# A change to a kernel

A Trainium2 kernel in Tile for eight cores. Each change is traced through the code before it is run; then its result is given, and at the end why.

## The inputs

From the reference program:

~~~python
D_MODEL = 1024
BATCH = 1
SEQ = 512
DEPTH = 2
N_MIXERS = 2
N_META = 16
N_HEADS = 8
HEAD_DIM = D_MODEL // (2 * N_HEADS)
V_DIM = 2 * HEAD_DIM
CONV_WIDTH = 3
CONV_GROUPS = 8
D_FF = 4 * D_MODEL
Q_BLOCK = 128
RMS_EPS = 1e-6
N_ATTN_LAYERS = (DEPTH + 1) // 2
N_CONV_LAYERS = DEPTH // 2
DEPTH_2 = 1
CHUNK = 64
D_MIX = D_MODEL
D_POOL = D_MIX // 2
POOL_WINDOWS = (2, 4, 8, 16)
N_POOL_GROUPS = len(POOL_WINDOWS)
POOL_GROUP = D_POOL // N_POOL_GROUPS
D_RWKV = D_MIX - D_POOL
RWKV_HEAD = 64
N_RWKV_HEADS = D_RWKV // RWKV_HEAD
DECAY_LORA = 64
AAA_LORA = 64
D_SHIFT = 3 * D_RWKV + DECAY_LORA + AAA_LORA
D_IN = 2 * D_POOL + D_SHIFT + D_RWKV
NORM_EPS = 1e-6
GN_EPS = 64e-5
_drawn_inputs = setup_float32
def setup_float32(seed=0):
    out = dict(first_inputs(seed))
    for name, value in second_inputs(seed + 1).items():
        if name != "x":
            out[name + "_2"] = value
    return out
def setup_float32(seed=0):
    import zlib
    import numpy as np
    out = dict(_drawn_inputs(seed))
    spreads = {}
    factors = {'pool_scale_2': 7.931,
     'a0_2': 6.386,
     'k_k_2': 21.71,
     'k_a_2': 3.415,
     'gn_gain_2': 6.109,
     'gn_bias_2': 28.195}
    for name, (base, spread) in spreads.items():
        noise = np.random.default_rng([zlib.crc32(name.encode()), seed]).standard_normal(out[name].shape)
        drawn = base * np.exp(spread * noise) if base else spread * noise
        out[name] = __import__('jax').numpy.asarray(drawn.astype(out[name].dtype))
    for name, factor in factors.items():
        out[name] = (out[name] * factor).astype(out[name].dtype)
    return out
def setup_inputs():
    return {k: jnp.asarray(v).astype(jnp.bfloat16) for k, v in setup_float32(0).items()}
~~~

## The kernel

This version passes the check below. Parts that the changes do not touch are left out, as marked.

~~~python
import math
import concourse.bass as bass
from concourse import mybir
from concourse.masks import make_identity
BF = mybir.dt.bfloat16
F32 = mybir.dt.float32
U8 = mybir.dt.uint8
AF = mybir.ActivationFunctionType
OP = mybir.AluOpType
AXL = mybir.AxisListType
GROUPS = [list(range(8))]
EPS = 1e-6
GN_EPS = 64e-5
CDEC = math.exp(-0.5)
_ALL = ("core_a", "core_b", "hbm")
def input_shard_spec():
    return {
        "w_up": (None, None, _ALL),
        "w_down": (None, _ALL, None),
    }
def kernel(tc, ins, outs):
    nc = tc.nc
    V, S, G, T, SY = nc.vector, nc.scalar, nc.gpsimd, nc.tensor, nc.sync
    pid = nc.partition_id()
    def after(bi, dep):
        tc.add_manual_dep(bi.ins, dep.ins.name, mybir.DependencyInfo(mybir.DependencyClass.Sync, mybir.DependencyReason.DATA), reason="load gate")
    def bc(ap, shape, axis):
        return ap.unsqueeze(axis).to_broadcast(shape)
    S.preload_act_table_set("natural_log_exp_and_others")
    def nosync(bi, dep):
        tc.add_manual_dep(bi.ins, dep.ins.name, mybir.DependencyInfo(mybir.DependencyClass.NoSync, mybir.DependencyReason.DATA), reason="order")
    def rsq(out, in_, eps, scale=1.0, tmp=None, bias2=None):
        tmp = out if tmp is None else tmp
        n = out.shape[0]
        a = S.activation(out=tmp, in_=in_, func=AF.Ln, bias=eps[0:n], scale=scale)
        if bias2 is None:
            b = S.activation(out=out, in_=tmp, func=AF.Exp, scale=-0.5)
        else:
            b = S.activation(out=out, in_=tmp, func=AF.Exp, scale=-0.5, bias=bias2[0:n])
        return a, b
    with tc.sbuf_pool(name="wts", bufs=1) as W, tc.sbuf_pool(name="per", bufs=1) as P, tc.sbuf_pool(name="rot", bufs=2) as R2:
        win_cm = tc.sbuf_pool(name="win", bufs=1)
        WI = win_cm.__enter__()
        w_in1 = WI.tile([128, 8, 3072], BF, name="w_in1")
        warm = P.tile([128, 128], BF, name="warm")
        V.memset(warm[:], 0.0)
        xt = P.tile([128, 4, 1024], BF, name="xt", tag="ev")
        xts = [xt[:, t, :] for t in range(4)]
        for t in range(4):
            SY.dma_start(out=xts[t], in_=ins["x"][0, t * 128:(t + 1) * 128, :])
        xm = P.tile([16, 1024], BF, name="xm")
        S.dma_start(out=xm[:], in_=ins["meta_tokens"][:, :])
        wq = P.tile([128, 8, 3, 128], BF, name="wq", tag="dcv")
        for j in range(3):
            SY.dma_start(out=wq[:, :, j, :], in_=ins["w_in"][0, :, bass.ds(pid * 128 + j * 1024, 128)].rearrange("(k p) c -> p k c", p=128))
        vrow = P.tile([128, 128], BF, name="vrow")
        G.memset(vrow[:], 0.0)
        vrow2 = P.tile([128, 128], BF, name="vrow2")
        G.memset(vrow2[:], 0.0)
        S.dma_start(out=vrow[0:64, :], in_=ins["norm_g"].rearrange("l j (k p) -> (l j k) p", p=128))
        S.dma_start(out=vrow[104:105, :], in_=ins["subln_g"][:, :])
        lv = P.tile([128, 256], BF, name="lv")
        S.dma_start(out=lv[:], in_=ins["lambda_params"][0].rearrange("a b -> (a b)").partition_broadcast(128))
        def late_vectors(mm):
            after(SY.dma_start(out=vrow2[80:104, :], in_=ins["conv_w"][0].rearrange("j (k p) -> (j k) p", p=128)), mm)
            after(SY.dma_start(out=vrow2[64:72, :], in_=ins["norm_gain_2"][0].rearrange("(k p) -> k p", p=128)), mm)
            after(SY.dma_start(out=vrow2[72:80, :], in_=ins["final_gain_2"].rearrange("(k p) -> k p", p=128)), mm)
            mu = ins["shift_mu_2"][0]
            after(SY.dma_start(out=vrow2[105:106, :].rearrange("o (a b) -> o a b", a=2), in_=mu[0:1024].rearrange("(a b) -> a b", a=2)[:, bass.ds(pid * 64, 64)].unsqueeze(0)), mm)
            after(SY.dma_start(out=vrow2[106:107, 0:64], in_=mu[bass.ds(pid * 64 + 1024, 64)].unsqueeze(0)), mm)
            after(SY.dma_start(out=vrow2[107:108, :], in_=mu[1536:1664].unsqueeze(0)), mm)
            for i, nm in enumerate(["w0_2", "a0_2", "k_k_2", "k_a_2", "r_k_2", "gn_gain_2", "gn_bias_2"]):
                if nm == "r_k_2":
                    src = ins[nm][0].rearrange("h n -> (h n)")[bass.ds(pid * 64, 64)]
                else:
                    src = ins[nm][0, bass.ds(pid * 64, 64)]
                after(SY.dma_start(out=vrow2[108 + i:109 + i, :].rearrange("o (a b) -> o a b", a=2), in_=src.unsqueeze(0).to_broadcast([2, 64]).unsqueeze(0)), mm)
            after(SY.dma_start(out=vrow2[115:116, 0:64], in_=ins["pool_scale_2"][0, bass.ds(pid * 64, 64)].unsqueeze(0)), mm)
        epsc = P.tile([128, 4], F32, name="epsc")
        G.memset(epsc[:, 0:1], EPS)
        G.memset(epsc[:, 1:2], GN_EPS)
        G.memset(epsc[:, 2:3], 10 * math.log(2.0))
        G.memset(epsc[:, 3:4], 0.0)
        eps1, epsg, ln10, zero1 = epsc[:, 0:1], epsc[:, 1:2], epsc[:, 2:3], epsc[:, 3:4]
        ident = P.tile([128, 128], BF, name="ident")
        make_identity(nc, ident[:])
        onesD = P.tile([128, 128], BF, name="onesD")
        G.memset(onesD[:], 1.0 / 1024)
        ones128 = P.tile([128, 128], BF, name="ones128")
        G.memset(ones128[:], 1.0 / 128)
        slt = P.tile([128, 8], F32, name="slt")
        for h in range(8):
            G.memset(slt[:, h:h + 1], 8.0 * 2.0 ** -(h + 1))
        slope = P.tile([128, 1], F32, name="slope")
        V.tensor_copy(slope[:], slt[:, bass.ds(pid, 1)])
        bt_i = P.tile([128, 528], F32, name="bt_i", tag="part0")
        G.iota(bt_i[:], pattern=[[1, 528]], base=-400, channel_multiplier=-1, allow_small_or_imprecise_dtypes=True)
        bt = P.tile([128, 528], F32, name="bt", tag="part1")
        hold = []
        bti = V.tensor_scalar(out=bt[:], in0=bt_i[:], scalar1=slope[:], scalar2=None, op0=OP.mult)
        B8 = P.tile([128, 528], F32, name="B8", tag="part2")
        G.affine_select(out=B8[:], in_=bt[:], compare_op=OP.is_ge, fill=-1e30, base=400, pattern=[[-1, 528]], channel_multiplier=1)
        B8m = P.tile([2, 16], F32, name="B8m")
        bmi = P.tile([2, 16], F32, name="bmi")
        G.iota(bmi[:], pattern=[[1, 16]], base=-14, channel_multiplier=-1, allow_small_or_imprecise_dtypes=True)
        bmt = P.tile([2, 16], F32, name="bmt")
        bmti = V.tensor_scalar(out=bmt[:], in0=bmi[:], scalar1=slope[0:2], scalar2=None, op0=OP.mult)
        lastm = G.affine_select(out=B8m[:], in_=bmt[:], compare_op=OP.is_ge, fill=-1e30, base=14, pattern=[[-1, 16]], channel_multiplier=1)
        def load_sq(src, name, **kw):
            w = W.tile([128, 8, 1024], BF, name=name, tag="wo", bufs=2)
            return w
        hres = P.tile([128, 8, 66], F32, name="hres")
        halo = nc.dram_tensor("halo_rows", [8, 2, 1024], BF)
        nosync(G.dma_start(out=halo[0], in_=ins["meta_tokens"][14:16, :]), lastm)
        nosync(G.dma_start(out=halo[1:8], in_=ins["x"][0, 0:448, :].rearrange("(j t) d -> j t d", t=64)[:, 62:64, :]), lastm)
        xo = P.tile([66, 1024], BF, name="xo", tag="maT")
        nosync(G.dma_start(out=xo[2:66, :], in_=ins["x"][0, bass.ds(pid * 64, 64), :]), lastm)
        G.dma_start(out=xo[0:2, :], in_=halo[bass.ds(pid, 1)].rearrange("o t d -> (o t) d"))
        w_out0 = W.tile([128, 8, 1024], BF, name="w_out0", tag="wo", bufs=2)
        SY.dma_start(out=w_out0[:], in_=ins["w_out"][0].rearrange("(k p) c -> p k c", p=128))
        wup0 = W.tile([128, 8, 512], BF, name="wup0", tag="wup")
        SY.dma_start(out=wup0[:], in_=ins["w_up"][0].rearrange("(k p) c -> p k c", p=128))
        wdn0 = W.tile([128, 4, 1024], BF, name="wdn0", tag="wdn")
        SY.dma_start(out=wdn0[:], in_=ins["w_down"][0].rearrange("(k p) c -> p k c", p=128))
        for q in range(3):
            SY.dma_start(out=w_in1[:, q, :], in_=ins["w_in"][1, q * 128:(q + 1) * 128, :])
        hT = P.tile([128, 8, 528], BF, name="hT", tag="rec")
        QK = P.tile([128, 2, 528], BF, name="QK", tag="part3")
        Vt = [P.tile([128, 128], BF, name=f"Vt{t}") for t in range(4)]
        Vm = P.tile([16, 128], BF, name="Vm")
        ob = P.tile([128, 8, 66], BF, name="ob")
        oall = P.tile([128, 8, 66], BF, name="oall")
        vec = P.tile([128, 128], F32, name="vec")
        gs = P.tile([128, 1], F32, name="gs")
        psA_cm = tc.psum_pool(name="psA", bufs=1)
        PS = psA_cm.__enter__()
        def pst(shape=(128, 512), dt=F32, tag="A", bufs=3, name=None):
            return PS.tile(list(shape), dt, name=name or "pst", tag=tag, bufs=bufs)
        pwm = pst()
        def ballast(n, dep=None):
            for _ in range(n):
                mm = T.matmul(pwm[:, 0:128], warm[:], warm[:], start=True, stop=True)
                if dep is not None:
                    nosync(mm, dep)
        ballast(50)
        pv = pst(dt=BF, shape=(128, 128))
        pvt = T.transpose(pv[:], vrow[:], ident[:])
        vcopy = V.tensor_copy(vec[:], pv[:])
        gsi = V.tensor_scalar(out=gs[:], in0=vec[:, 104:105], scalar1=0.8, scalar2=None, op0=OP.mult)
        ballast(32, pvt)
        ss = P.tile([128, 5], F32, name="ss")
        V.memset(ss[:], 1024.0)
        rs = P.tile([128, 5], F32, name="rs")
        dgs = {}
        for lo, hi, work in ((0, 2, ((0, 0), (1, 1))), (2, 5, ((2, 1), (4, 0), (3, 0)))):
            for t, on_v in work:
                x, n = (xm, 16) if t == 4 else (xts[t], 128)
                if on_v:
                    junkv = R2.tile([128, 1024], BF, name="junkv")
                    V.tensor_tensor_reduce(out=junkv[0:n], in0=x[0:n, :], in1=x[0:n, :], scale=1.0, scalar=0.0, op0=OP.mult, op1=OP.add, accum_out=ss[0:n, t:t + 1])
                else:
                    junk = R2.tile([128, 1024], BF, name="junk")
                    sq_ = S.activation(out=junk[0:n], in_=x[0:n, :], func=AF.Square, accum_out=ss[0:n, t:t + 1])
            if lo == 2:
                nosync(sq_, rs_exp)
            rs_exp = rsq(rs[:, lo:hi], ss[:, lo:hi], eps1, scale=1.0 / 1024)[1]
            for t in range(lo, hi):
                dg = P.tile([128, 128], BF, name=f"dg{t}")
                lastdg = V.tensor_scalar(out=dg[:], in0=ident[:], scalar1=rs[:, t:t + 1], scalar2=None, op0=OP.mult)
                dgs[t] = dg
                if t >= 2:
                    hold.append(lastdg)
        lvv = lv[:].rearrange("p (a b n) -> p a b n", a=2, b=2)
        lpr = P.tile([128, 2, 64], F32, name="lpr")
        hold += [bti, bmti, gsi]
        l0 = V.tensor_tensor(out=lpr[:], in0=lvv[:, :, 0, :], in1=lvv[:, :, 1, :], op=OP.mult)
        nosync(l0, lastdg)
        lsum = P.tile([128, 2], F32, name="lsum")
        V.tensor_reduce(out=lsum[:], in_=lpr[:], axis=AXL.X, op=OP.add)
        lex = P.tile([128, 2], F32, name="lex")
        S.activation(out=lex[:], in_=lsum[:], func=AF.Exp)
        nlam = P.tile([128, 1], F32, name="nlam")
        V.tensor_scalar(out=nlam[:], in0=lex[:, 1:2], scalar1=lex[:, 0:1], scalar2=-0.2, op0=OP.subtract, op1=OP.add)
        def stageA(x, n, col0, t):
            dg = dgs[t]
            for q in range(2):
                pt = pst()
                for kk in range(4):
                    k = 4 * q + kk
                    T.matmul(pt[:, kk * n:(kk + 1) * n], x[0:n, k * 128:(k + 1) * 128], dg[0:n, 0:n], start=True, stop=True)
                if q == 0:
                    evac = V.tensor_tensor(out=hT[:, 4 * q:4 * q + 4, col0:col0 + n], in0=pt[:, 0:4 * n].rearrange("p (k n) -> p k n", k=4),
                                    in1=bc(vec[:, 4 * q:4 * q + 4], [128, 4, n], 2), op=OP.mult)
                    if t == 0:
                        for bi in hold:
                            nosync(bi, evac)
                else:
                    for kk in range(4):
                        S.activation(out=hT[:, 4 + kk, col0:col0 + n], in_=pt[:, kk * n:(kk + 1) * n], func=AF.Copy, scale=vec[:, 4 + kk:5 + kk])
            if t == 0:
                ballast(10)
            pq = pst()
            for j in range(2):
                for k in range(8):
                    T.matmul(pq[:, j * n:(j + 1) * n], wq[:, k, j, :], hT[:, k, col0:col0 + n], start=(k == 0), stop=(k == 7))
# ... lines 206 to 209 left out
        def attend(i):
# ... lines 211 to 214 left out
            sums = R2.tile([128, 2], F32, name="sums")
            nmx = R2.tile([128, 2], F32, name="nmx")
            ps, ds = [], []
            for c in range(2):
                sp = pst(tag="S", bufs=2, name="sp")
                qc, kc = QK[64 * c:64 * c + 64, 0, q0:q0 + nq], QK[64 * c:64 * c + 64, 1]
                tn = R2.tile([128, 528], F32, name="tn")
                acc = nmx[0:nq, c:c + 1]
                if i == 3:
                    spm = pst(name="spm")
                    nmm = R2.tile([128, 1], F32, name="nmm")
# ... lines 226 to 236 left out
                p = R2.tile([128, 528], BF, name=f"p{c}")
                S.activation(out=p[0:nq, 0:16 + nk], in_=tn[0:nq, 0:16 + nk], func=AF.Exp, bias=nmx[0:nq, c:c + 1], scale=-1.0, accum_out=sums[0:nq, c:c + 1])
                ps.append(p)
                rr = R2.tile([128, 1], F32, name=f"rr{c}")
                V.reciprocal(rr[0:nq], sums[0:nq, c:c + 1])
                dd = R2.tile([128, 128], BF, name=f"d{c}")
# ... lines 243 to 251 left out
            am = R2.tile([16, 128], BF, name="am")
            V.tensor_copy(am[:, 0:nq], po[0:16, 256:256 + nq])
            nb = nk // 128
            if nb:
                aT = R2.tile([128, 512], BF, name="aT")
# ... lines 257 to 266 left out
            sq = R2.tile([128, 128], BF, name="sqo")
            S.activation(out=sq[:, 0:nq], in_=po[:, 0:nq], func=AF.Square)
            T.matmul(po[:, 128:128 + nq], ones128[:], sq[:, 0:nq], start=True, stop=True)
            rsd = R2.tile([128, 128], F32, name="rsd")
# ... lines 271 to 280 left out
        def tile_qkv(t):
            pq = stageA(xts[t], 128, 16 + 128 * t, t)
            V.tensor_copy(Vt[t][:], pq[:, 256:384])
# ... lines 284 to 290 left out
        for q in range(2):
# ... lines 292 to 297 left out
            V.tensor_copy(hres[:, 4 * q:4 * q + 4, :], pr[:, 0:264].rearrange("p (k n) -> p k n", k=4))
        def exchange(dst, src, **kw):
            with tc.collective(replica_groups=GROUPS, shared_outs=[dst], sems=1) as cc:
                (recv,) = cc.sems
                inc = cc.remote_dma_broadcast_einops(dst, src, remote_sem=recv, **kw)
                cc.wait_inc(recv, inc, acquire=[dst])
        exchange(oall[:], ob[:], rearrange="R p S f -> S p R f")
        psA_cm.__exit__(None, None, None)
        PS_cm = tc.psum_pool(name="psB", bufs=1)
        PS = PS_cm.__enter__()
        def ps1(name="b", dt=F32, w=512):
            return PS.tile([128, w], dt, name=name, tag="B", bufs=8)
        M_ = P
        def stat_rstd(sq, n):
            st = ps1("st")
            for k in range(8):
                T.matmul(st[:, 0:n], onesD[:], sq[:, k, 0:n], start=(k == 0), stop=(k == 7))
            rstd = R2.tile([128, 66], F32, name="rstd")
            rsq(rstd[:, 0:n], st[:, 0:n], eps1)
            return rstd
        def post_norm(mps, gcol, n, o):
            sq = R2.tile([128, 8, 66], BF, name="sq")
            mg = R2.tile([128, 8, 66], F32, name="mg")
            for q in range(2):
                S.activation(out=sq[:, 4 * q:4 * q + 4, 0:n], in_=mps[q], func=AF.Square)
                V.tensor_tensor(out=mg[:, 4 * q:4 * q + 4, 0:n], in0=mps[q], in1=bc(vec[:, gcol + 4 * q:gcol + 4 * q + 4], [128, 4, n], 2), op=OP.mult)
            rstd = stat_rstd(sq, n)
            V.tensor_tensor(out=mg[:, :, 0:n], in0=mg[:, :, 0:n], in1=bc(rstd[:, 0:n], [128, 8, n], 1), op=OP.mult)
            V.tensor_tensor(out=hres[:, :, o:o + n], in0=hres[:, :, o:o + n], in1=mg[:, :, 0:n], op=OP.add)
        def pre_norm(gcol, n, o, out):
            sq = R2.tile([128, 8, 66], BF, name="sq")
            hg = R2.tile([128, 8, 66], F32, name="hg")
            S.activation(out=sq[:, :, 0:n], in_=hres[:, :, o:o + n], func=AF.Square)
            V.tensor_tensor(out=hg[:, :, 0:n], in0=hres[:, :, o:o + n], in1=bc(vec[:, gcol:gcol + 8], [128, 8, n], 2), op=OP.mult)
            rstd = stat_rstd(sq, n)
            V.tensor_tensor(out=out, in0=hg[:, :, 0:n], in1=bc(rstd[:, 0:n], [128, 8, n], 1), op=OP.mult)
        def proj(w, rhs, n, hook=None):
            mps = []
            for q in range(2):
                pm = ps1("pm")
                for kk in range(4):
                    c = 4 * q + kk
                    for k in range(8):
                        mm = T.matmul(pm[:, kk * n:(kk + 1) * n], w[:, k, c * 128:(c + 1) * 128], rhs(k), start=(k == 0), stop=(k == 7))
                        if hook is not None and c == 0 and k == 0:
                            hook(mm)
                mps.append(pm[:, 0:4 * n].rearrange("p (k n) -> p k n", k=4))
            return mps
        def mlp(wup, wdn, gpre, gpost, n, o, l, hooks, hook2):
            hb = R2.tile([128, 8, n], BF, name=f"hb{l}", bufs=1)
            pre_norm(gpre, n, o, hb[:])
            ev = P.tile([128, 8, 8, n], BF, name=f"ev{l}", tag="ev")
            exchange(ev[:], hb[:], repeat="R p a f -> S p R a f")
            aT = P.tile([128, 4, 2, 4 * n], BF, name=f"aT{l}", tag="maT")
            for j in range(4):
                for hf in range(2):
                    pu = ps1("pu")
                    for k in range(8):
                        mm = T.matmul(pu[:, 0:4 * n], wup[:, k, j * 128:(j + 1) * 128], ev[:, 4 * hf:4 * hf + 4, k, :], start=(k == 0), stop=(k == 7))
                    if j == 0 and hf == 0:
                        hooks(mm)
                    ru = R2.tile([128, 4 * n], BF, name="ru")
                    S.activation(out=ru[:], in_=pu[:, 0:4 * n], func=AF.Relu)
                    V.tensor_tensor(out=aT[:, j, hf, :], in0=ru[:], in1=ru[:], op=OP.mult)
            rec = P.tile([128, 4, 8, 2, n], BF, name=f"rec{l}", tag="rec")
            parts = [P.tile([128, 8, 2, n], BF, name=f"part{l}{g}", tag=f"part{g}") for g in range(4)]
            with tc.collective(replica_groups=GROUPS, shared_outs=[rec[:]], sems=4) as cc:
                for g in range(4):
                    for c in range(2):
                        for hf in range(2):
# ... lines 368 to 375 left out
                            else:
                                S.copy(out=dst, in_=src)
                    inc = cc.remote_dma_broadcast_einops(rec[:, g], parts[g][:], remote_sem=cc.sems[g], rearrange="R p S c f -> S p R c f")
                    cc.wait_inc(cc.sems[g], inc, acquire=[rec[:, g]])
            mps = []
            for q in range(2):
# ... lines 382 to 390 left out
        w_out1 = W.tile([128, 8, 1024], BF, name="w_out1", tag="wo", bufs=2)
        def load_win(lo, hi, mm):
            for q in range(lo, hi):
                after(SY.dma_start(out=w_in1[:, q, :], in_=ins["w_in"][1, q * 128:(q + 1) * 128, :]), mm)
        wz = W.tile([128, 8, 576], BF, name="wz")
        lw = P.tile([128, 64], BF, name="lw")
        pw = P.tile([128, 64], BF, name="pw")
        later = {}
        def load_wz(lo, hi, mm):
            wi = ins["w_in_2"][0].rearrange("(k p) c -> p k c", p=128)
            for (c0, wd, off) in ((256, 128, 2560), (0, 64, pid * 64 + 1024), (64, 64, pid * 64 + 1536),
                                  (128, 64, pid * 64 + 2048), (192, 64, pid * 64 + 2688),
                                  (384, 128, (pid // 2) * 128), (512, 64, pid * 64 + 512))[lo:hi]:
                src = wi[:, :, off:off + wd] if isinstance(off, int) else wi[:, :, bass.ds(off, wd)]
                after(SY.dma_start(out=wz[:, :, c0:c0 + wd], in_=src), mm)
        def hook_a(mm):
            later["mm"] = mm
            load_win(6, 8, mm)
            late_vectors(mm)
        def hook_b(mm):
            after(SY.dma_start(out=w_out1[:], in_=ins["w_out"][1].rearrange("(k p) c -> p k c", p=128)), mm)
            later["wup"] = W.tile([128, 8, 512], BF, name="wup1", tag="wup")
            later["wdn"] = W.tile([128, 4, 1024], BF, name="wdn1", tag="wdn")
            after(SY.dma_start(out=later["wup"][:], in_=ins["w_up"][1].rearrange("(k p) c -> p k c", p=128)), mm)
            after(SY.dma_start(out=later["wdn"][:], in_=ins["w_down"][1].rearrange("(k p) c -> p k c", p=128)), mm)
# ... lines 416 to 422 left out
        def gate(bi):
            after(bi, later["mm"])
        def cmask(name, dt=BF):
            t = P.tile([128, 128], dt, name=name)
            return t
        bones = P.tile([128, 128], BF, name="bones")
# ... lines 429 to 431 left out
        b64 = P.tile([128, 128], BF, name="b64")
        gate(G.tensor_scalar(out=b64[:], in0=bones[:], scalar1=1.0 / 64, scalar2=None, op0=OP.mult))
        cent = P.tile([128, 128], BF, name="cent")
        G.tensor_tensor(out=cent[:], in0=ident[:], in1=b64[:], op=OP.subtract)
        rkm = P.tile([128, 128], BF, name="rkm")
        gate(G.tensor_scalar(out=rkm[:], in0=bones[:], scalar1=vec[:, 112:113], scalar2=None, op0=OP.mult))
        I32 = mybir.dt.int32
        pi = R2.tile([128, 64], I32, name="pi")
        gate(G.iota(pi[:], pattern=[[0, 64]], base=0, channel_multiplier=1))
        V.tensor_scalar(out=pi[:], in0=pi[:], scalar1=63, scalar2=None, op0=OP.bitwise_and)
        fi = R2.tile([128, 64], I32, name="fi")
        gate(G.iota(fi[:], pattern=[[1, 64]], base=0, channel_multiplier=0))
        xi = R2.tile([128, 64], I32, name="xi")
        V.tensor_tensor(out=xi[:], in0=pi[:], in1=fi[:], op=OP.bitwise_xor)
        mk = P.tile([128, 5, 64], BF, name="mk")
        for j, op in enumerate((OP.is_gt, OP.is_lt, OP.is_le, OP.is_lt, OP.is_le)):
            V.tensor_tensor(out=mk[:, j, :], in0=pi[:], in1=fi[:], op=op)
        i64 = P.tile([128, 64], BF, name="i64")
        V.tensor_tensor(out=i64[:], in0=pi[:], in1=fi[:], op=OP.is_equal)
        lmask = []
        for lb in range(6):
            ybm = R2.tile([128, 64], I32, name="ybm")
            V.tensor_scalar(out=ybm[:], in0=xi[:], scalar1=lb, scalar2=None, op0=OP.logical_shift_right)
            lm = P.tile([128, 4, 2, 64], U8, name=f"lm{lb}")
# ... lines 456 to 459 left out
        smask = P.tile([128, 256], F32, name="smask")
        gate(G.memset(smask[:], 1.0))
        gate(G.memset(smask[:].rearrange("p (c t) -> p c t", t=64)[:, :, 0:1], 0.0))
        ptab = P.tile([128, 8, 5], F32, name="ptab")
# ... lines 464 to 468 left out
        pcol = P.tile([128, 5], F32, name="pcol")
        V.tensor_copy(pcol[:], ptab[:, bass.ds(pid, 1), :].rearrange("p o c -> p (o c)"))
        cnt = P.tile([128, 16], F32, name="cnt")
        gate(G.iota(cnt[:], pattern=[[1, 16]], base=1, channel_multiplier=0, allow_small_or_imprecise_dtypes=True))
        rcnt = P.tile([128, 17], F32, name="rcnt")
# ... lines 474 to 476 left out
        v2 = P.tile([128, 8], F32, name="v2")
# ... lines 478 to 481 left out
        hc = P.tile([128, 8, 66], BF, name="hc")
        pre_norm(32, 66, 0, hc[:])
        wup1, wdn1 = later["wup"], later["wdn"]
        w2 = W.tile([128, 8, 1024], BF, name="w2", tag="wo", bufs=2)
        def load_w2(hh, mm):
            after(SY.dma_start(out=w2[64 * hh:64 * hh + 64], in_=ins["w_out_2"][0, 512 * hh:512 * hh + 512, :].rearrange("(r p) c -> p r c", p=64)), mm)
        def hook_d(mm):
            load_wz(0, 7, mm)
            after(SY.dma_start(out=lw[0:64, :], in_=ins["w_up_2"][0, :, bass.ds(pid * 64, 64)]), mm)
            after(SY.dma_start(out=lw[64:128, :], in_=ins["a_up_2"][0, :, bass.ds(pid * 64, 64)]), mm)
            after(SY.dma_start(out=pw[:], in_=ins["pool_w_2"][0, bass.ds(pid // 2, 1), :, bass.ds((pid % 2) * 64, 64)].rearrange("o c d -> (o c) d")), mm)
        dcv = P.tile([128, 24, 128], BF, name="dcv")
        for jk in range(24):
            G.tensor_scalar(out=dcv[:, jk, :], in0=ident[:], scalar1=vec[:, 80 + jk:81 + jk], scalar2=None, op0=OP.mult)
        by = P.tile([128, 8, 64], BF, name="by")
        for q in range(2):
# ... lines 498 to 505 left out
            cs = R2.tile([128, 4, 66], BF, name="cs")
            S.copy(out=cs[:], in_=pcs[0])
            cu = R2.tile([128, 4, 66], BF, name="cu")
            V.tensor_tensor(out=cu[:], in0=pcs[1], in1=cs[:], op=OP.mult)
            bs = R2.tile([128, 4, 64], BF, name="bs")
# ... lines 511 to 521 left out
        X = P.tile([128, 4, 2, 64], BF, name="X")
        G.tensor_copy(X[:].rearrange("p a b t -> p (a b) t"), i64[:].unsqueeze(1).to_broadcast([128, 8, 64]))
        late_cm = tc.sbuf_pool(name="late", bufs=1, reuse_waits="tile")
        LT = late_cm.__enter__()
        h5 = LT.tile([128, 8, 64], BF, name="h5")
        pre_norm(64, 64, 2, h5[:])
        ev = P.tile([128, 8, 8, 64], BF, name="ev2", tag="ev")
        exchange(ev[:], h5[:], repeat="R p a f -> S p R a f")
        def zmm(c0, m):
            pz = ps1("pz")
            for k in range(8):
                later["zmm"] = T.matmul(pz[0:m, :], wz[:, k, c0:c0 + m], ev[:, :, k, :], start=(k == 0), stop=(k == 7))
            return pz
        def shifted(pz, idx):
            zs = R2.tile([128, 513], BF, name="zs")
            G.memset(zs[:, 0:1], 0.0)
            S.activation(out=zs[:, 1:513], in_=pz[:], func=AF.Copy, scale=vec[:, 105 + idx:106 + idx])
            return zs
        def chunked(ap, hh):
            return ap.rearrange("p (s two t) -> p s two t", two=2, t=64)[:, :, hh, :]
        def shift_split(pz, zs, idx, dsts):
            for (dst, row) in dsts:
                for hh in range(2):
                    V.scalar_tensor_tensor(out=dst[64 * hh:64 * hh + 64].rearrange("p (s t) -> p s t", t=64), in0=chunked(pz[row:row + 64, :], hh), scalar=v2[row:row + 64, idx:idx + 1],
                                           in1=chunked(zs[row:row + 64, 0:512], hh), op0=OP.mult, op1=OP.add)
        def lt(shape, dt, name):
            return LT.tile(shape, dt, name=name)
# ... lines 549 to 556 left out
        tanhs.append(S.activation(out=sh3[0:64, :], in_=sh3[0:64, :], func=AF.Tanh))
# ... lines 558 to 565 left out
        tanhs.append(S.activation(out=thw[:], in_=plw[:, 0:256], func=AF.Tanh, scale=0.5, bias=v2[:, 3:4]))
        tha = lt([128, 256], F32, "tha")
        tanhs.append(S.activation(out=tha[:], in_=pla[:, 0:256], func=AF.Tanh, scale=0.5, bias=v2[:, 4:5]))
        zs = shifted(pz1, 0)
        shift_split(pz1, zs, 0, ((ks_, 64), (rs_, 0)))
        logw = lt([128, 256], F32, "logw")
        V.tensor_scalar(out=logw[:], in0=thw[:], scalar1=-CDEC / 2, scalar2=-CDEC / 2, op0=OP.mult, op1=OP.add)
        L = lt([128, 256], F32, "Lc")
        V.tensor_tensor_scan(out=L[:], data0=smask[:], data1=logw[:], initial=0.0, op0=OP.mult, op1=OP.add)
        L3 = L[:].rearrange("p (c t) -> p c t", t=64)
        D1 = lt([128, 256], F32, "D1")
        D13 = D1[:].rearrange("p (c t) -> p c t", t=64)
        V.tensor_tensor(out=D13, in0=L3, in1=L3[:, :, 31:32].to_broadcast([128, 4, 64]), op=OP.subtract)
        D3 = lt([128, 256], F32, "D3")
        V.tensor_tensor(out=D3[:], in0=D1[:], in1=logw[:], op=OP.subtract)
        E1, E2, E3 = [lt([128, 256], F32, n) for n in ("E1", "E2", "E3")]
        S.activation(out=E3[:], in_=D3[:], func=AF.Exp)
        S.activation(out=E2[:], in_=D1[:], func=AF.Exp, scale=-1.0)
        S.activation(out=E1[:], in_=D1[:], func=AF.Exp)
        kk0 = lt([128, 256], F32, "kk0")
        G.tensor_scalar(out=kk0[:], in0=ks_[:], scalar1=vec[:, 110:111], scalar2=None, op0=OP.mult)
        ksq = lt([128, 256], BF, "ksq")
        S.activation(out=ksq[:], in_=ks_[:], func=AF.Square, scale=vec[:, 110:111])
        pks = ps1("pks")
        T.matmul(pks[:, 0:256], bones[:], ksq[:], start=True, stop=True)
        rn = lt([128, 256], F32, "rn")
        V.tensor_scalar(out=rn[:], in0=pks[:, 0:256], scalar1=1e-24, scalar2=None, op0=OP.max)
        kt = lt([128, 256], F32, "kt")
        V.tensor_scalar(out=kt[:], in0=tha[:], scalar1=v2[:, 5:6], scalar2=v2[:, 6:7], op0=OP.mult, op1=OP.add)
        k2 = lt([128, 256], F32, "k2")
        V.tensor_tensor(out=k2[:], in0=kt[:], in1=ks_[:], op=OP.mult)
        kap = lt([128, 256], BF, "kap")
        V.tensor_tensor(out=kap[:], in0=k2[:], in1=E2[:], op=OP.mult)
        na = lt([128, 256], F32, "na")
        G.tensor_scalar(out=na[:], in0=tha[:], scalar1=-0.5, scalar2=-0.5, op0=OP.mult, op1=OP.add)
        nae = lt([128, 256], F32, "nae")
        G.tensor_tensor(out=nae[:], in0=na[:], in1=E2[:], op=OP.mult)
        AR = lt([128, 2, 256], BF, "AR")
        V.tensor_tensor(out=AR[:, 1, :], in0=rs_[:], in1=E1[:], op=OP.mult)
        pz2 = zmm(128, 128)
        zs = shifted(pz2, 1)
        shift_split(pz2, zs, 1, ((vs_, 0), (gb_, 64)))
        tgb = lt([128, 256], F32, "tgb")
        tanhs.append(S.activation(out=tgb[:], in_=gb_[:], func=AF.Tanh, scale=0.5))
        pz5 = zmm(512, 64)
        tga = P.tile([64, 512], F32, name="tga", tag="maT")
        tanhs.append(S.activation(out=tga[:], in_=pz5[0:64, :], func=AF.Tanh, scale=0.5))
        pre = S.preload_act_table_set("natural_log_exp_and_others")
        for tt in tanhs:
            nosync(pre, tt)
        la, _ = rsq(rn[:], rn[:], zero1, scale=2.0 ** 20, bias2=ln10)
        nosync(la, pre)
        kk = lt([128, 256], F32, "kk")
        V.tensor_tensor(out=kk[:], in0=kk0[:], in1=rn[:], op=OP.mult)
        V.tensor_tensor(out=AR[:, 0, :], in0=kk[:], in1=E3[:], op=OP.mult)
        bn = lt([128, 256], BF, "bn")
        V.tensor_tensor(out=bn[:], in0=kk[:], in1=nae[:], op=OP.mult)
        pz4 = zmm(384, 128)
        u0 = P.tile([128, 528], F32, name="u0", tag="part0")
        G.memset(u0[:, 0:16], 0.0)
        S.copy(out=u0[:, 16:528], in_=pz4[:])
        def ch(c):
            return slice(64 * (c % 2), 64 * (c % 2) + 64), c // 2, slice(64 * (c // 2), 64 * (c // 2) + 64)
        CM = lt([128, 4, 5, 64], BF, "CM")
        TOK = lt([128, 4, 5, 64], BF, "TOK")
        WU = lt([128, 4, 2, 64], BF, "WU")
        ptk = ps1("ptk", dt=BF, w=1024)
        ptv = ptk[:].rearrange("p (s j t) -> p s j t", s=4, j=4)
        for c in range(8):
            rows, sl, cols = ch(c)
            T.transpose(ptv[rows, sl, 2, :], kap[rows, cols], ident[rows, rows])
            T.transpose(ptv[rows, sl, 3, :], vs_[rows, cols], ident[rows, rows])
        S.copy(out=TOK[:, :, 3:5, :], in_=ptv[:, :, 2:4, :])
        pas = []
        for sl in range(4):
            pa = ps1("pa")
            pas.append(pa)
            for hh in range(2):
                rows, _, cols = ch(2 * sl + hh)
                arv = AR[rows, :, cols]
                T.matmul(pa[rows, 0:64], AR[rows, 0, cols], bn[rows, cols], start=True, stop=True)
                T.matmul(pa[rows, 64:192].rearrange("p (a t) -> p a t", a=2), bn[rows, cols], arv, start=True, stop=True)
                T.matmul(pa[rows, 192:320].rearrange("p (a t) -> p a t", a=2), kap[rows, cols], arv, start=True, stop=True)
            V.tensor_tensor(out=CM[:, sl], in0=pa[:, 0:320].rearrange("p (a t) -> p a t", a=5), in1=mk[:], op=OP.mult)
        for g in range(2):
            V.copy_predicated(X[:, 2 * g:2 * g + 2], lmask[0][:, 2 * g:2 * g + 2], CM[:, 2 * g:2 * g + 2, 0:2, :])
        ptk2 = ps1("ptk2", dt=BF, w=1024)
        ptv2 = ptk2[:, 0:512].rearrange("p (s j t) -> p s j t", s=4, j=2)
        def side_work():
            for c in range(8):
                rows, sl, cols = ch(c)
                T.transpose(ptv2[rows, sl, 0, :], AR[rows, 0, cols], ident[rows, rows])
                T.transpose(ptv2[rows, sl, 1, :], bn[rows, cols], ident[rows, rows])
            S.copy(out=TOK[:, :, 0, :], in_=ptv2[:, :, 0, :])
            S.copy(out=TOK[:, :, 2, :], in_=ptv2[:, :, 1, :])
            pm = ps1("pmv")
            for c in range(8):
                rows, sl, cols = ch(c)
                T.matmul(pm[rows, cols], CM[rows, sl, 3, :], TOK[rows, sl, 4, :], start=True, stop=True)
            S.copy(out=TOK[:, :, 1, :], in_=pm[:, 0:256].rearrange("p (s t) -> p s t", t=64))
        for li in range(1, 6):
            last = li == 5
            lo = 1 if last else 0
            m12s, rrs, mss = [], [], []
            for g in range(2):
                m12 = ps1("m12")
                m12v = m12[:, 0:256].rearrange("p (s d t) -> p s d t", s=2, d=2)
                for c in range(4 * g, 4 * g + 4):
                    rows, sl, _ = ch(c)
                    if not last:
                        T.matmul(m12v[rows, sl - 2 * g, 0, :], CM[rows, sl, 1, :], X[rows, sl, 0, :], start=True, stop=True)
                    T.matmul(m12v[rows, sl - 2 * g, 1, :], CM[rows, sl, 0, :], X[rows, sl, 1, :], start=True, stop=True)
                ms = R2.tile([128, 2, 2, 64], BF, name=f"ms{g}")
                S.copy(out=ms[:, :, lo:2, :], in_=m12v[:, :, lo:2, :])
                mss.append(ms)
            if li == 1:
                side_work()
            for g in range(2):
                rr = ps1("rr")
                rrv = rr[:, 0:256].rearrange("p (s d t) -> p s d t", s=2, d=2)
                for c in range(4 * g, 4 * g + 4):
                    rows, sl, _ = ch(c)
                    if not last:
                        T.matmul(rrv[rows, sl - 2 * g, 0, :], X[rows, sl, 1, :], mss[g][rows, sl - 2 * g, 0, :], start=True, stop=True)
                    T.matmul(rrv[rows, sl - 2 * g, 1, :], X[rows, sl, 0, :], mss[g][rows, sl - 2 * g, 1, :], start=True, stop=True)
                V.copy_predicated(X[:, 2 * g:2 * g + 2, lo:2, :], lmask[li][:, 2 * g:2 * g + 2, lo:2, :], rrv[:, :, lo:2, :])
        lcx = lt([128, 4], F32, "lcx")
        G.memset(lcx[0:64, 0:1], 0.0)
        G.tensor_copy(lcx[64:128, :], D13[0:64, :, 63])
        G.tensor_copy(lcx[0:64, 1:4], D13[64:128, 0:3, 63])
        G.tensor_tensor(out=lcx[:], in0=lcx[:], in1=L3[:, :, 31], op=OP.add)
        esc = lt([128, 4], F32, "esc")
        S.activation(out=esc[:], in_=lcx[:], func=AF.Exp)
        RQ = lt([128, 4, 64], BF, "RQ")
        GT = lt([128, 4, 64], BF, "GT")
        HS = lt([128, 4, 64], F32, "HS")
        Z = lt([128, 4, 64], BF, "Z")
        G.memset(Z[0:64, 0, :], 0.0)
        pwu = ps1("pwu")
        pwv = pwu[:].rearrange("p (s t) -> p s t", s=4)
        for g in range(2):
            for c in range(4 * g, 4 * g + 4):
                rows, sl, _ = ch(c)
                T.matmul(pwv[rows, sl, :], X[rows, sl, 1, :], TOK[rows, sl, 0:2, :].rearrange("p a t -> p (a t)"), start=True, stop=True)
            (S.copy if g == 0 else V.tensor_copy)(out=WU[:, 2 * g:2 * g + 2].rearrange("p s a t -> p s (a t)"), in_=pwv[:, 2 * g:2 * g + 2, :])
        pg = ps1("pg")
        ph = ps1("ph")
        prq = ps1("prq")
        yps = ps1("yps")
        for c in range(8):
            rows, sl, cols = ch(c)
            if c < 7:
                orow, _, ocol = ch(c + 1)
                T.matmul(ph[orow, ocol], TOK[rows, sl, 3, :], TOK[rows, sl, 4, :], start=True, stop=False)
                T.matmul(ph[orow, ocol], TOK[rows, sl, 2, :], WU[rows, sl, 1, :], start=False, stop=True)
            T.matmul(pg[rows, cols], WU[rows, sl, 0, :], TOK[rows, sl, 2, :], start=True, stop=True)
        phv = ph[:, 0:256].rearrange("p (s t) -> p s t", t=64)
        V.tensor_tensor(out=HS[64:128], in0=phv[64:128], in1=esc[64:128].unsqueeze(2).to_broadcast([64, 4, 64]), op=OP.mult)
        V.tensor_copy(Z[64:128, 0, :], HS[64:128, 0, :])
        V.tensor_tensor(out=GT[:], in0=pg[:, 0:256].rearrange("p (s t) -> p s t", t=64), in1=i64[:].unsqueeze(1).to_broadcast([128, 4, 64]), op=OP.add)
        V.tensor_tensor(out=HS[0:64, 1:4], in0=phv[0:64, 1:4], in1=esc[0:64, 1:4].unsqueeze(2).to_broadcast([64, 3, 64]), op=OP.mult)
        pzcs = []
        yzp = ps1("yzp")
        def outputs():
            for c in range(8):
                rows, sl, cols = ch(c)
                T.matmul(prq[rows, cols], WU[rows, sl, 0, :], CM[rows, sl, 2, :], start=True, stop=True)
            for c in range(8):
                rows, sl, cols = ch(c)
                T.matmul(yps[rows, cols], TOK[rows, sl, 4, :], CM[rows, sl, 4, :], start=True, stop=False)
                T.matmul(yps[rows, cols], WU[rows, sl, 1, :], CM[rows, sl, 2, :], start=False, stop=True)
            V.tensor_tensor(out=RQ[:].rearrange("p s t -> p (s t)"), in0=prq[:, 0:256], in1=AR[:, 1, :], op=OP.add)
        for c in range(1, 7):
            rows, sl, cols = ch(c)
            orow, osl, _ = ch(c + 1)
            pz_ = ps1("pzc")
            T.matmul(pz_[orow, 0:64], GT[rows, sl, :], Z[rows, sl, :], start=True, stop=True)
            V.scalar_tensor_tensor(out=Z[orow, osl, :], in0=pz_[orow, 0:64], scalar=esc[orow, osl:osl + 1], in1=HS[orow, osl, :], op0=OP.mult, op1=OP.add)
            if c == 1:
                outputs()
        for c in range(8):
            rows, sl, cols = ch(c)
            T.matmul(yzp[rows, cols], Z[rows, sl, :], RQ[rows, sl, :], start=True, stop=True)
        prev = u0
        for l in range(4):
            nx = P.tile([128, 528], F32, name=f"us{l}", tag=f"part{1 + l % 2}")
            G.memset(nx[:, 0:16], 0.0)
            G.tensor_scalar(out=nx[:, 16:528], in0=prev[:, 16 - (1 << l):528 - (1 << l)], scalar1=pcol[:, l:l + 1], scalar2=None, op0=OP.mult)
            G.tensor_tensor(out=nx[:, 16:528], in0=nx[:, 16:528], in1=prev[:, 16:528], op=OP.add)
            prev = nx
        pl = P.tile([128, 512], F32, name="pl", tag="part3")
        G.tensor_scalar(out=pl[:, 16:512], in0=prev[:, 32:528], scalar1=rcnt[:, 16:17], scalar2=None, op0=OP.mult)
        G.tensor_tensor(out=pl[:, 0:16], in0=prev[:, 16:32], in1=rcnt[:, 0:16], op=OP.mult)
        plb = lt([128, 512], BF, "plb")
        G.tensor_tensor(out=plb[:], in0=pl[:], in1=u0[:, 16:528], op=OP.subtract)
        V.tensor_scalar(out=tga[:], in0=tga[:], scalar1=0.5, scalar2=0.5, op0=OP.mult, op1=OP.add)
        V.tensor_tensor(out=tga[:], in0=tga[:], in1=pz5[0:64, :], op=OP.mult)
        pmix = ps1("pmix")
        T.matmul(pmix[0:64, :], pw[:], plb[:], start=True, stop=True)
        ysrc = lt([128, 8, 64], BF, "ysrc")
        V.scalar_tensor_tensor(out=ysrc[0:64].rearrange("p a b -> p (a b)"), in0=pmix[0:64, :], scalar=vec[0:64, 115:116], in1=tga[:], op0=OP.mult, op1=OP.mult)
        rk = lt([128, 256], BF, "rk")
        G.tensor_tensor(out=rk[:], in0=rs_[:], in1=k2[:], op=OP.mult)
        pbo = ps1("pbo")
        T.matmul(pbo[:, 0:256], rkm[:], rk[:], start=True, stop=True)
        V.tensor_scalar(out=tgb[:], in0=tgb[:], scalar1=0.5, scalar2=0.5, op0=OP.mult, op1=OP.add)
        sg = lt([128, 256], F32, "sg")
        V.tensor_tensor(out=sg[:], in0=tgb[:], in1=gb_[:], op=OP.mult)
        p1 = lt([128, 256], F32, "p1")
        V.tensor_tensor(out=p1[:], in0=pbo[:, 0:256], in1=vs_[:], op=OP.mult)
        V.scalar_tensor_tensor(out=p1[:], in0=p1[:], scalar=vec[:, 114:115], in1=sg[:], op0=OP.add, op1=OP.mult)
        sgg = lt([128, 256], F32, "sgg")
        V.tensor_scalar(out=sgg[:], in0=sg[:], scalar1=vec[:, 113:114], scalar2=None, op0=OP.mult)
        yi = lt([128, 256], F32, "yi")
        S.copy(out=yi[:], in_=yps[:, 0:256])
        yb = lt([128, 256], BF, "yb")
        V.tensor_tensor(out=yb[:], in0=yzp[:, 0:256], in1=yi[:], op=OP.add)
        pyc = ps1("pyc")
        T.matmul(pyc[:, 0:256], cent[:], yb[:], start=True, stop=True)
        ysq = lt([128, 256], BF, "ysq")
        S.activation(out=ysq[:], in_=pyc[:, 0:256], func=AF.Square)
        yg = lt([128, 256], F32, "yg")
        V.tensor_tensor(out=yg[:], in0=pyc[:, 0:256], in1=sgg[:], op=OP.mult)
        pva = ps1("pva")
        T.matmul(pva[:, 0:256], b64[:], ysq[:], start=True, stop=True)
        rv = lt([128, 256], F32, "rv")
        rsq(rv[:], pva[:, 0:256], epsg)
        V.tensor_tensor(out=yg[:], in0=yg[:], in1=rv[:], op=OP.mult)
        for hh in range(2):
            V.tensor_tensor(out=ysrc[64:128].rearrange("p (s two) t -> p s two t", two=2)[:, :, hh, :], in0=yg[64 * hh:64 * hh + 64].rearrange("p (s t) -> p s t", t=64),
                            in1=p1[64 * hh:64 * hh + 64].rearrange("p (s t) -> p s t", t=64), op=OP.add)
        yall = LT.tile([128, 8, 64], BF, name="yall")
        exchange(yall[:], ysrc[:], rearrange="R p S f -> S p R f")
        mps = proj(w2, lambda k: yall[:, k, :], 64)
        for q in range(2):
            V.tensor_tensor(out=hres[:, 4 * q:4 * q + 4, 2:66], in0=mps[q], in1=hres[:, 4 * q:4 * q + 4, 2:66], op=OP.add)
        xf = LT.tile([128, 8, 64], BF, name="xf")
        pre_norm(72, 64, 2, xf[:])
        pf = ps1("pf", dt=BF, w=1024)
        for n in range(8):
            T.transpose(pf[64 * (n // 4):64 * (n // 4) + 64, 128 * (n % 4):128 * (n % 4) + 128], xf[:, n, :], ident[:])
        fo = LT.tile([128, 512], BF, name="fo")
        V.tensor_copy(fo[:, 0:256], pf[:, 0:256])
        S.copy(out=fo[:, 256:512], in_=pf[:, 256:512])
        allo = P.tile([128, 8, 512], BF, name="allo", tag="ev")
        exchange(allo[:], fo[:], repeat="R p f -> S p R f")
        for hh in range(2):
            eng = SY if hh == 0 else S
            eng.dma_start(out=outs[0][0].rearrange("(r t) d -> t r d", t=64)[:, :, 512 * hh:512 * hh + 512], in_=allo[64 * hh:64 * hh + 64])
        late_cm.__exit__(None, None, None)
        PS_cm.__exit__(None, None, None)
~~~

## The check

Each version is built for the chip and then run in the instruction-level simulator with its race detector on. The run must end, and the outputs must be finite and agree with the reference within bounds. A version can fail by a data race, a semaphore race, a deadlock, NaN or inf, wrong values, a read of memory that it has not written, or a refusal by the build. The simulator fills memory that was never written with NaN and refuses most reads of bytes that still belong to an earlier tile. Tile gives a tile its slot at its first write; tiles of one tag take their slots in the order in which the code first writes them, while other ready work may be reordered; a deadlock over slots is found when the kernel is built. The race detector takes semaphore waits and drains, with what follows from them, as order. Queue order serves between TensorE's matmuls and transposes, except in the row-tile case below; on another engine it does not order a compute instruction's write after an earlier compute instruction's read, whatever the distance. It also counts as data races, when nothing orders them, two engines on one PSUM bank and 32-partition quadrant, reads included; two matmuls from different row tiles of one tiling mode into one bank and quadrant; and two Pool instructions in which different Q7 cores both read or both write the same 16 partitions, the cores being counted from each operand's start partition. A wait on an engine's compute instruction covers its earlier compute instructions. Most reads of SBUF or PSUM bytes last written under another tensor's name are refused, padding included.

## Change 1, to the kernel above

~~~diff
--- before.py
+++ after.py
@@ -2,6 +2,7 @@
 import concourse.bass as bass
 from concourse import mybir
 from concourse.masks import make_identity
+from concourse.replica_groups import get_cc_xor_peer_info
 BF = mybir.dt.bfloat16
 F32 = mybir.dt.float32
 U8 = mybir.dt.uint8
@@ -808,7 +809,14 @@
         V.tensor_copy(fo[:, 0:256], pf[:, 0:256])
         S.copy(out=fo[:, 256:512], in_=pf[:, 256:512])
         allo = P.tile([128, 8, 512], BF, name="allo", tag="ev")
-        exchange(allo[:], fo[:], repeat="R p f -> S p R f")
+        with tc.collective(replica_groups=GROUPS, shared_outs=[allo[:]], sems=1) as cc:
+            for arm in tc.SwitchCoreId([mybir.EngineType.Pool]):
+                r = arm.logical % 8
+                peers = [get_cc_xor_peer_info(arm.logical - r + j, j, node_id_4=arm.node_id_4) for j in range(8)]
+                cc.remote_dma(allo[:, r, :], fo[:], remote_sem=cc.sems[0], pid=peers[r].peer_pid, routing_id=peers[r].peer_routing_id,
+                              dma_engine_mask=peers[r].peer_dma_mask)
+                if r == 0:
+                    cc.wait_inc(cc.sems[0], sum(p.peer_dma_mask.bit_count() for p in peers), acquire=[allo[:]])
         for hh in range(2):
             eng = SY if hh == 0 else S
             eng.dma_start(out=outs[0][0].rearrange("(r t) d -> t r d", t=64)[:, :, 512 * hh:512 * hh + 512], in_=allo[64 * hh:64 * hh + 64])
~~~

### Trace

1. The diff, in order.
   - Hunk 1 imports `get_cc_xor_peer_info`.
   - Hunk 2 removes the last `exchange(allo[:], fo[:], repeat="R p f -> S p R f")`, which was a broadcast plus a wait on every core.
   - In its place is a collective with one semaphore and a Pool switch over core ids. Each arm sets `r`, builds a list `peers`, issues one `cc.remote_dma` of `fo` into `allo[:, r, :]`, and runs `cc.wait_inc` only if `r == 0`.
   - `allo` keeps tag "ev" and shape [128, 8, 512] BF. The two output DMAs on SY and S are unchanged.

2. Who receives? `peers[j]` is `get_cc_xor_peer_info(arm.logical - r + j, j, ...)`. By its name the helper gives the peer reached by xor of the two arguments; its body is not printed.
   - Group base 0, j=0: 0 xor 0 = 0.
   - j=3: 3 xor 3 = 0.
   - j=7: 7 xor 7 = 0.
   So `peers[r]` describes core r sending to core 0 of its group. All eight sends have one target.

3. Do the slots collide on the target? Core 0 writes `allo[:, 0, :]`, core 3 writes `allo[:, 3, :]` and core 7 writes `allo[:, 7, :]`. Each slice is 512 x 2 = 1024 bytes per partition and the slices are disjoint. The source `fo[:]` is [128, 512], matching `allo[:, r, :]`. Nothing overlaps among the incoming writes.

4. Does the wait count match? Core 0 waits for `sum(p.peer_dma_mask.bit_count() for p in peers)`, the mask sizes of all eight senders, and each sender uses `dma_engine_mask=peers[r].peer_dma_mask`. If each named engine posts +1, which is how the Trainium skill's DMA page describes completion counting (one strongly ordered increment per participating engine), the sum is exactly the full arrival. A partial count would not release core 0. Core 0 then has all eight slices, under `acquire=[allo[:]]`.

5. Are the sends safe against the old user of the slot on core 0? The "ev" slot earlier held `ev2`, read by `zmm` in matmuls. The removed `exchange` used the same `tc.collective(..., shared_outs=[dst])` form to announce the destination, and the new block names `shared_outs=[allo[:]]` too. Whether the ready signal is formed the same way with one-target arms is not on the page; no contradiction is visible.

6. Is `fo` complete before the Pool sends? `V.tensor_copy(fo[:, 0:256], ...)` and `S.copy(out=fo[:, 256:512], ...)` are the writers, and `cc.remote_dma` names `fo[:]` as its source. Tile tracks that read, so both halves are waited for. Pool touches no PSUM here, and a DMA from SBUF is legal for it.

7. What do cores 1 to 7 hold in `allo`? Trace core 3: arm r=3, one send whose destination is core 0's `allo[:, 3, :]`, and the guard `if r == 0:` is false, so there is no wait. Nobody addresses core 3, since step 2 gives target 0 for every sender. No other line writes `allo`: it has the `P.tile(...)` call, the collective and then the reads.

8. Do those cores still read it? The output loop stands outside the switch and under no guard: `eng.dma_start(out=outs[0][0]..., in_=allo[64 * hh:64 * hh + 64])` runs for hh=0 on SY and hh=1 on S, on all eight cores. On core 3 it reads 8 x 512 x 2 = 8192 bytes per partition. The slot's previous tile is `ev2`, [128, 8, 8, 64] BF, also 8 x 8 x 64 x 2 = 8192 bytes. Every byte read on core 3 was last written under the name `ev2`, in the MLP-style exchange of `h5`. Neither padding nor unwritten space is involved; the whole region carries an older tile's data.

9. Might that end as a race or as wrong values? On cores 1 to 7 no write into `allo` is in flight, so there is nothing to race with. The values would be finite bf16 numbers from the normalised hidden state, giving a wrong output if the read were allowed, but the check refuses most reads of bytes last written under another tensor's name. The refusal comes before any comparison.

10. Could a hang come first? Only core 0 waits on the new semaphore, and its count is supplied by step 4. Cores without a wait go on. No cycle is seen.

11. Ranking: the gather to core 0 looks consistent, but seven cores copy out an `allo` that nothing filled, on every schedule. The forecast is a refused read of the earlier tile's bytes by the output DMAs on cores 1 to 7. Wrong values are the next candidate if the collective's declaration renames those bytes, and a builder refusal over the one-arm wait is less likely.

Verdict before the run: it reads memory that it has not written, or goes out of bounds (chance of passing: 11 in 100).

### Result

The version read memory that it had not written, or went out of bounds.

~~~text
concourse.bass_interp.WorkerFailure: Worker process crashed during simulation: 3 (exit code 1), 6 (exit code 1)
Worker 3 raised RuntimeError: Attempt to read data for sbuf tensor allo_2695 (id: 303) accessed memory that's potentially conflicting with
- ev2_2017 (line 529, id: 230)
(The other workers' errors are in this exception's `raised`, and on stderr.)
~~~

## Why change 1 failed

Another version passed the same check. Against the failing version:

~~~diff
--- before.py
+++ after.py
@@ -765,6 +765,8 @@
         T.matmul(pmix[0:64, :], pw[:], plb[:], start=True, stop=True)
         ysrc = lt([128, 8, 64], BF, "ysrc")
         V.scalar_tensor_tensor(out=ysrc[0:64].rearrange("p a b -> p (a b)"), in0=pmix[0:64, :], scalar=vec[0:64, 115:116], in1=tga[:], op0=OP.mult, op1=OP.mult)
+        allo = P.tile([128, 8, 512], BF, name="allo", tag="ev")
+        G.memset(allo[:], 0.0)
         rk = lt([128, 256], BF, "rk")
         G.tensor_tensor(out=rk[:], in0=rs_[:], in1=k2[:], op=OP.mult)
         pbo = ps1("pbo")
@@ -808,7 +810,6 @@
         fo = LT.tile([128, 512], BF, name="fo")
         V.tensor_copy(fo[:, 0:256], pf[:, 0:256])
         S.copy(out=fo[:, 256:512], in_=pf[:, 256:512])
-        allo = P.tile([128, 8, 512], BF, name="allo", tag="ev")
         with tc.collective(replica_groups=GROUPS, shared_outs=[allo[:]], sems=1) as cc:
             for arm in tc.SwitchCoreId([mybir.EngineType.Pool]):
                 r = arm.logical % 8
~~~

The new block sends everything to core 0. `peers[r]` is built from `get_cc_xor_peer_info(arm.logical - r + j, j, ...)`, and each core issues one `cc.remote_dma(allo[:, r, :], fo[:], ...)`. If the helper xors its arguments, as its name suggests (its body is not printed), the target for every r is core 0 of the group. Whatever the helper returns, eight sends of one slice each can fill only one core's `allo`. With that target nothing fills it on cores 1 to 7, yet the output loop after the switch runs `in_=allo[64 * hh:64 * hh + 64]` on every core.

`allo` has tag "ev" in a pool with bufs=1, so it takes the slot of `ev2`. Both are 8192 bytes per partition, so the read covers bytes last written as `ev2`. The rule against such a read comes from the check's description, and the message names `allo_2695` against `ev2_2017` on core 2. Core 5 crashed as well; its error is not printed.

In the repair, `G.memset(allo[:], 0.0)` with the earlier `P.tile` writes all of `allo` on every core. That silences the check rather than completing the gather: by the code cores 1 to 7 then copy out zeros. The pass suggests that their outputs are not compared.

The refusal is the simulator's; a chip would likely copy stale finite values there (not run). Whether that harms depends on whose output is used. In the first kernel the broadcast `exchange` filled `allo` on all eight cores.

The trace in hindsight. Steps 7 and 8 decided it: no send addresses core 3, while the output DMAs run there. The 8192-byte counts are right.

Step 10's "Only core 0 waits on the new semaphore" is false. As called here, `cc.wait_inc` only declares a count; a dependent after the join waits for the largest count over the arms, and the join pads the other arms. So the output DMAs on all eight cores have a satisfied wait, and there is still no hang. Step 7's "so there is no wait" fails likewise for those DMAs.

Step 2's target rests on the unprinted helper; the message agrees with it. The result settles step 9's order: the refused read came first. The passing version still leaves cores 1 to 7 without the gathered data.

To carry over. When a broadcast to all cores becomes a send to one core, check each later unguarded read of the destination on the cores that no longer receive, and ask who last wrote its pool slot there. A pass gained by a zero fill does not show that those cores hold the result.
